# A change to a kernel

A Trainium2 kernel in raw Bass. Each change is traced through the code before it is run; then its result is given, and at the end why.

## The inputs

From the reference program:

~~~python
D_MODEL = 1024
BATCH = 1
SEQ = 512
DEPTH = 2
HEAD_DIM = 64
N_EVEN = (DEPTH + 1) // 2
N_ODD = DEPTH // 2
NORM_EPS = 1e-6
D_FF = ((8 * D_MODEL // 3 + 255) // 256) * 256
POOL_WINDOWS = (2, 4, 8, 16)
POOL_GROUPS = len(POOL_WINDOWS)
POOL_WIDTH = D_MODEL // 4
POOL_GC = POOL_WIDTH // POOL_GROUPS
ATTN_Q_HEADS = (3 * D_MODEL // 4) // HEAD_DIM
ATTN_KV_HEADS = ATTN_Q_HEADS // 3
GQA_GROUP = ATTN_Q_HEADS // ATTN_KV_HEADS
WINDOW = 128
ATTN_BLOCK = 128
ROPE_THETA = 10000.0
EVEN_IN = POOL_WIDTH + (ATTN_Q_HEADS + 2 * ATTN_KV_HEADS) * HEAD_DIM
EVEN_MIX = POOL_WIDTH + ATTN_Q_HEADS * HEAD_DIM
CONV_CH = D_MODEL // 2
CONV_K = 31
SSM_INNER = D_MODEL
SSM_HEAD_DIM = 64
SSM_HEADS = SSM_INNER // SSM_HEAD_DIM
SSM_GROUPS = 4
SSM_STATE = 128
SSM_CONV = 4
SSM_CHUNK = 128
SSM_XBC = SSM_INNER + 2 * SSM_GROUPS * SSM_STATE
ODD_IN = 2 * CONV_CH + SSM_INNER + SSM_XBC + 2 * SSM_HEADS
ODD_MIX = CONV_CH + SSM_INNER
GRID_W = 64
Q_BLOCK = 128
EPS = 1e-6
def setup_inputs(seed=0):
    out = dict(first_inputs(seed))
    for name, value in second_inputs(seed + 1).items():
        if name != "x":
            out[name + "_2"] = value
    return out
def setup_inputs(seed=0):
    import zlib
    import numpy as np
    out = dict(_drawn_inputs(seed))
    spreads = {}
    factors = {'ev_sink': 8.0,
     'cv_ln_b': 4.383,
     'ssm_conv_b': 2.782,
     'q_norm_g_2': 7.412,
     'k_norm_g_2': 7.501,
     'q_a_norm_g_2': 5.779}
    for name, (base, spread) in spreads.items():
        noise = np.random.default_rng([zlib.crc32(name.encode()), seed]).standard_normal(out[name].shape)
        drawn = base * np.exp(spread * noise) if base else spread * noise
        out[name] = jnp.asarray(drawn.astype(out[name].dtype))
    for name, factor in factors.items():
        out[name] = (out[name] * factor).astype(out[name].dtype)
    return out
~~~

## The kernel

This version passes the check below. Parts that the changes do not touch are left out, as marked.

~~~python
from collections import namedtuple
from contextlib import ExitStack
import concourse.bass as bass
import numpy as np
from concourse import mybir
P = 128
S = 512
D = 1024
KD = D // P
F = 2816
NF = F // P
EPS = 1e-6
RING = 6
AHEAD = 5
HALF = S // 2
# ... lines 16 to 19 left out
FIRST_PHASE, AFTER_MIXER, AFTER_MLP = range(3)
PIECES = 4
PIECE = 256
OPEN, WHOLE = 3, 2
FIRST = OPEN + WHOLE
SUM_K, FACTOR_K = 0, 4
ACCS = 5
STAT, SPREAD = 5, 6
# ... lines 28 to 34 stand in the diff
DONE_ORDER = [("b11", 0), ("t1", 0), ("t1", 1), ("b11", 1)] + DOWN_BLOCKS[4:]
OPERAND = {1: "b11", 5: "t1", 3: "b22", 6: "t2", 7: "t3", 2: "b21", 4: "t4"}
QUARTERS = ("b11", "t3", "b22", "b21")
# ... lines 38 to 43 stand in the diff
                     2: (("split", "t1", 0), ("sum", "t1", 1), ("sum", "t2", 1)), 1: (("split", "t1", 1), ("sum", "t3", 1))}}
MADE = ("t1", "t2", "t4")
SUMS = [("t1", 0), ("t2", 0), ("t3", 0), ("t1", 1), ("t2", 1), ("t3", 1), ("t4", 0), ("t4", 1)]
SPLITS_T = [("t1", 0), ("t1", 1), ("t2", 0), ("t2", 1), ("t4", 0), ("t4", 1)]
HD = 64
NEG = -1e30
POOL_W, Q_HEADS, KV_HEADS = 256, 12, 4
EVEN_PAIRS = [(0, 3), (1, 4), (2, 5), (6, 9), (7, 10), (8, 11)]
EVEN_ORDER = [("lin", 0), ("lin", 1), ("lin", 2), ("lin", 3), ("lin", 4), ("rot", 2), ("rot", 3)]
# ... lines 53 to 55 left out
CONV_K, CONV_T = 31, 4
SSM_K = 4
SH, SG, SN = 16, 4, 128
ODD_LINS = 2 * CONV_T + 16 + 1 + 8
STEPS_AT = 6
LOG_TERMS = 7
WEIGHTS, LAG = 10, 6
QR, KR = 3, 2
RAWS = 5
QK = 96
# ... lines 66 to 69 left out
class Counts:
    def __init__(self):
        self.blocks = 0
        self.tiles = 0
        self.hidden = 0
        self.sums = 0
        self.squares = 0
        self.norms = 0
# ... lines 78 to 82 left out
        self.chunks = 0
        self.marks = {}
    def at(self, name):
        return self.marks.get(name, 0)
    def copy(self):
        k = Counts()
        k.blocks, k.tiles, k.hidden, k.sums, k.squares = self.blocks, self.tiles, self.hidden, self.sums, self.squares
        k.norms, k.xr, k.xn, k.units, k.heads = self.norms, self.xr, self.xn, self.units, self.heads
        k.rounded, k.chunks = self.rounded, self.chunks
        k.marks = dict(self.marks)
# ... lines 93 to 108 stand in the diff
    def step(self, ins):
        self.n += 1
        ins.then_inc(self.sem, 1)
        return self.n
    def link(self, ins):
        self.eng.wait_ge(self.sem, self.step(ins))
def build(nc, t, stop=99):
    with ExitStack() as ctx:
        def sb(name, shape, dt=F32):
            return ctx.enter_context(nc.sbuf_tensor(name, shape, dt))
        def sem(name):
            return ctx.enter_context(nc.semaphore(name))
        def over(under, *tensors):
            with ExitStack() as same:
                return [same.enter_context(nc.sbuf_tensor(name, shape, dt)) for name, shape, dt in tensors]
# ... lines 124 to 127 left out
        xh = sb("xh", [P, KD, S], F32R)
        xl = sb("xl", [P, KD, S], F32R)
# ... lines 130 to 137 left out
        tok = sb("tok", [P, 4, 6])
# ... lines 139 to 145 left out
        factor = sqsum[:]
        sig, h = work[:, 0:2, :], work[:, 2:6, :]
        s_raw = tmp[:].rearrange("p a s -> p (a s)")[:, 0:3 * HALF]
# ... lines 149 to 152 left out
        e_tab, e_wg, e_small, e_nsink, e_mask, e_ident, _, e_pw, e_u, e_a, e_qk, e_v, m_hi, m_lo = over(
# ... lines 154 to 163 left out
        o_tab, o_small, o_a, o_r, o_dt, o_nr, o_mask, identb, o_r3, o_part, o_pick, _, o_x, o_b, o_c, o_xt, o_z, o_g, o_cv = over(
            "hh", *odd_fixed, ("o_xt", [P, 4, D], F32), ("o_z", [P, KD, S], F32), ("o_g", [P, CONV_T, S], F32),
            ("o_cv", [P, CONV_T, S], F32))
        y_lo, _, z_hi, g_hi = over("hh", *[(n + "_", s, d) for n, s, d in odd_fixed[:-2]], ("y_lo", [P, 2, SG, S], F32R),
# ... lines 168 to 175 left out
        b_tab, b_small, c_hi, c_lo, b_qk, b_va, b_rot, _, b_qn, b_qr, b_kn, b_kr, b_vb = over(
# ... lines 177 to 181 left out
        qk_lo, _, qn_lo, _, kn_lo = over("hh", *[(n + "_l", s, d) for n, s, d in tab2 + head2], ("qk_lo", [P, RAWS, S], F32R),
# ... lines 183 to 189 left out
        hidden = [("ph", [P, 8, S], F32R), ("pl", [P, 8, S], F32R), ("sh", [P, 4, 3 * HALF], F32R), ("sl", [P, 4, 3 * HALF], F32R)]
        ph, pl, sh, sl, extra_lo, y_tok = over("hh", *hidden, ("extra_lo", [P, 7, 1024], F32R), ("y_tok", [P, 4, D], F32))
# ... lines 192 to 196 left out
        with ExitStack() as same:
            same.enter_context(nc.psum_tensor("below", [P, 6, S], F32))
            sum_bank = same.enter_context(nc.psum_tensor("sum_bank", [P, 2 * S], F32))
        bank = [ctx.enter_context(nc.psum_tensor(f"bank{i}", [P, S], F32)) for i in range(8)]
# ... lines 201 to 204 left out
        blocks_done, acc_drained = sem("blocks_done"), sem("acc_drained")
        silu_done, pair_rounded, pair_split = sem("silu_done"), sem("pair_rounded"), sem("pair_split")
        pair_summed, w_summed, w_split = sem("pair_summed"), sem("w_summed"), sem("w_split")
        product_done, product_read = sem("product_done"), sem("product_read")
        tok_squared, tok_std, tok_rstd, tok_scaled, tok_halved, y_turned = (
# ... lines 210 to 215 left out
        h_ready = sem("h_ready")
        rstd_ready, spread_ready = sem("rstd_ready"), sem("spread_ready")
# ... lines 218 to 247 left out
        block = ctx.enter_context(nc.Block())
        widths, done, lo_slot, hi_slot, nth_load, lo_before, hi_before, pooled_up_to, not_before, parts_of = ([] for _ in range(10))
        def block_done(g):
            return done[g]
# ... lines 252 to 255 left out
        def drained(n):
            return ACCS + n + 1
# ... lines 258 to 260 left out
        def raw_of(g, cols):
            slot = lo_slot[g]
            return w_raw[:, slot, cols] if slot < RING else extra_raw[:, slot - RING, cols] if slot < LO_SLOTS - 1 else seventh_raw[:, cols]
# ... lines 264 to 269 left out
        def whole(g):
            return slice(0, widths[g])
        def load(sp, g, src):
            need = max(0 if lo_before[g] is None else block_done(lo_before[g]), not_before[g])
            if need:
                sp.wait_ge(blocks_done, need)
            sp.dma_start(raw_of(g, slice(0, src.shape[1])), src).then_inc(w_loaded[lo_slot[g]], 16)
        def loaded(eng, g):
            eng.wait_ge(w_loaded[lo_slot[g]], 16 * nth_load[g])
# ... lines 279 to 302 left out
        def round_ahead(act, g):
            round_to(act, g + AHEAD + 1)
        def rest_block(pool, g):
            name, b, sums, _ = parts_of[g] or (None, 0, 0, 0)
# ... lines 307 to 312 left out
            for at in range(0, widths[g], PIECE):
                part = slice(at, min(at + PIECE, widths[g]))
                ins = pool.tensor_tensor(lo_of(g, part), raw_of(g, part), hi_of(g, part).bitcast(F32), ALU.subtract)
# ... lines 316 to 324 left out
        def products(pe, out, g, hi, lo, first, last):
            for k in range(len(hi)):
                mm = three(pe, out, g, k, hi[k], lo[k], first and k == 0, last and k == len(hi) - 1)
            mm.then_inc(blocks_done, 1)
        def sum_squares(pe, src, first, mean=0, to=STAT):
# ... lines 330 to 333 left out
        def spread(pe, c, to=SPREAD):
            pe.wait_ge(rstd_ready, c.norms + 1)
            for n in range(4):
                mm = pe.transpose(bank[to][:, n * P:(n + 1) * P], stat[:, 1, n:n + 1].to_broadcast([P, P]), ident[:])
            mm.then_inc(spread_ready, 1)
        def std(act, c, n, source=STAT):
            act.wait_ge(squares_summed, c.squares + n)
            act.activation(stat[:, 0, 0:4], bank[source][:, 0:4], ACT.Sqrt, bias=EPS).then_inc(std_ready, 1)
# ... lines 342 to 348 stand in the diff
            for n in (2 * h, 2 * h + 1):
                tok = slice(n * P, (n + 1) * P)
                pe.matmul(bank[STAT][:, n:n + 1], sqsum[:, tok], meancol[:, 0:1], start=n == 0, stop=False,
                          skip_group_check=True)
                mm = pe.matmul(bank[STAT][:, n:n + 1], sq[:, 1, tok], meancol[:, 0:1], start=False, stop=True,
                               skip_group_check=True)
            mm.then_inc(squares_summed, 1)
        def post_spread_pe(pe, e, h):
            pe.wait_ge(rstd_ready, e.norms + 1 + h)
# ... lines 358 to 360 left out
            mm.then_inc(spread_ready, 1)
# ... lines 362 to 402 left out
        def grow_dve(dve, ch, e, gain, y, low):
# ... lines 404 to 406 left out
            def scaled(i):
                h, k = divmod(i, KD)
                if i % KD == 0:
                    dve.wait_ge(spread_ready, e.norms + 1 + h)
# ... lines 411 to 416 left out
            for i in range(2 * KD):
# ... lines 418 to 423 left out
                if i == 5:
                    post_rstd_dve(dve, e, 1)
                    dve.wait_ge(acc_drained, drained(e.tiles - 1))
                if i + 1 < 2 * KD:
                    scaled(i + 1)
                for j in lows(i):
# ... lines 430 to 436 stand in the diff
            def low(i):
                h, k = divmod(i, KD)
                dve.wait_ge(xh_ready, c.xn + i + 1)
                dve.scalar_tensor_tensor(out=xl[:, k, half(h)], in0=x[:, k, half(h)], scalar=gains[:, gain, k:k + 1],
                                         in1=xh[:, k, half(h)].bitcast(F32), op0=ALU.mult, op1=ALU.subtract)\
                   .then_inc(xl_ready, 1)
            if mode == FIRST_PHASE:
                for i in range(2 * KD):
                    low(i)
            elif mode == AFTER_MIXER:
                grow_dve(dve, ch, e, *prev, low)
            else:
                turn_dve(dve, e, *prev, low)
            dve.wait_ge(x_squared, c.at("sq") + 2 * KD)
            for k in range(1, KD):
                ins = dve.tensor_tensor(sqsum[:], work[:, 0, :] if k == 1 else sqsum[:], work[:, k, :], ALU.add)
                if k < KD - 1:
# ... lines 454 to 460 stand in the diff
            first = mode == FIRST_PHASE
            if mode == AFTER_MIXER:
                tail_square_act(act, c, e, 0)
                post_std_act(act, e, 0)
                post_end(c)
# ... lines 466 to 469 left out
            for i in range(2 * KD):
# ... lines 471 to 477 left out
                act.activation(work[:, k, half(h)], x[:, k, half(h)], ACT.Square).then_inc(x_squared, 1)
# ... lines 479 to 498 left out
        def pre_pe(pe, e, mode, opened):
            B, T = e.blocks, e.tiles
# ... lines 501 to 508 left out
            def high(i, tiles):
                h, k = divmod(i, KD)
                for j in tiles:
                    out, cols = bank[(T + j) % ACCS][:, half(h)], slice(k * P, (k + 1) * P)
                    pe.matmul(out, hi_of(B + j, cols), xh[:, k, half(h)], start=k == 0, stop=False)
                    pe.matmul(out, lo_of(B + j, cols), xh[:, k, half(h)], start=False, stop=False)
            def low(i, tiles):
                h, k = divmod(i, KD)
                pe.wait_ge(xl_ready, c.xn + i + 1)
                for j in tiles:
                    out, cols = bank[(T + j) % ACCS][:, half(h)], slice(k * P, (k + 1) * P)
# ... lines 520 to 557 left out
        def pre_end(c, mode):
            if mode == AFTER_MIXER:
                post_end(c)
            if mode != FIRST_PHASE:
                c.xr += 2 * KD
            if mode == AFTER_MLP:
                c.add("turned", 8)
                c.add("tok", 4)
            c.norms += 1
            c.add("std", 1)
            c.add("sq", 2 * KD)
            c.add("xadd", 1)
            c.squares += 1
            c.xn += 2 * KD
        def squares_pool(pool, ch, src, which, ready, done=None):
            for k in which:
# ... lines 574 to 578 left out
                ins = pool.tensor_tensor(sqsum[:], sqsum[:], sq[:, k % 2, :], ALU.add)
# ... lines 580 to 626 left out
        def row_act(act, e, q, g, t):
            n, row = 2 * e.at("tok") + 4 * g, 2 * g + t
            junk = tmp[:].rearrange("p a s -> p (a s)")
            if t == 0:
                act.wait_ge(*read_wait(q, 7, g))
                act.activation(junk[:, 0:S], y_tok[:, row + 1, S:D], ACT.Square, accum_out=tok[:, row + 1, 0:1]).then_inc(tok_squared, 1)
                act.wait_ge(tok_squared, n + 1)
                act.activation(tok[:, row + 1, 1:2], tok[:, row + 1, 0:1], ACT.Identity, bias=EPS, scale=1.0 / D).then_inc(tok_squared, 1)
                act.wait_ge(*read_wait(q, 6, g))
                act.wait_ge(*read_wait(q, 2, g))
                act.activation(junk, y_tok[:, row, :], ACT.Square, accum_out=tok[:, row, 0:1]).then_inc(tok_squared, 1)
                act.wait_ge(tok_squared, n + 3)
                act.activation(tok[:, row, 2:3], tok[:, row, 0:1], ACT.Sqrt, bias=EPS, scale=1.0 / D).then_inc(tok_std, 1)
            else:
                act.wait_ge(*read_wait(q, 4, g))
                act.activation(junk[:, 0:S], y_tok[:, row, 0:S], ACT.Square, accum_out=tok[:, row, 3:4]).then_inc(tok_squared, 1)
                act.wait_ge(tok_squared, n + 4)
                act.activation(tok[:, row, 2:3], tok[:, row, 3:4], ACT.Sqrt, bias=tok[:, row, 1:2], scale=1.0 / D).then_inc(tok_std, 1)
        def row_dve(dve, e, g, t):
            n, row = e.at("tok") + 2 * g + t + 1, 2 * g + t
            dve.wait_ge(tok_std, n)
# ... lines 648 to 654 stand in the diff
            cols = slice(0, S if t else D)
            act.activation(y_tok[:, row, cols], y_tok[:, row, cols], ACT.Copy, scale=tok[:, row, 4:5]).then_inc(tok_scaled, 1)
        def turn_bank(n):
            return bank[(6, 7, 5)[n % 3]]
        def turn_pe(pe, e, n):
            h, q = divmod(n, 4)
            if q == 0:
                pe.wait_ge(tok_scaled, e.at("tok") + 2 * h + 2)
                pe.wait_ge(tok_halved, e.at("tok") // 2 + h + 1)
# ... lines 664 to 670 left out
        def turn_dve(dve, e, gain, late, low):
            late(2)
            for i in range(2 * KD):
# ... lines 674 to 679 left out
                    row_dve(dve, e, 1, 0)
                if i == 3:
                    late(4)
                if i == 5:
                    row_dve(dve, e, 1, 1)
                for j in lows(i):
# ... lines 686 to 696 stand in the diff
            c.chunks += len(PARTS[kind])
            c.hidden += sum(PARTS[kind])
            if kind == "ffn":
                c.add("silu", sum(PARTS[kind]))
        def drains(final):
            tail = [(7, 0), (2, 0), (4, 0), (7, 1), (2, 1), (4, 1)] if final else [(7, 0), (7, 1), (2, 0), (2, 1), (4, 0), (4, 1)]
# ... lines 703 to 710 left out
        def read_count(q, prod, g):
            kept = [item for item in drains(q.final) if item[0] in (5, 1, 6, 7) or item == (2, 0)]
            return len(kept) * q.chunk + kept.index((prod, g)) + 1
        def read_wait(q, prod, g):
            if prod in (3, 4) or (prod, g) == (2, 1):
                return acc_drained, drained(q.out + out_tile(q.final, prod, g))
            return product_read, read_count(q, prod, g)
        def operand(q, name, b):
            return q.down + DOWN_BLOCKS.index((name, b))
        def in_chunk(q, order, item):
            return len(order) * q.chunk + order.index(item) + 1
# ... lines 722 to 733 stand in the diff
                                quarter(name, b)
                    elif j == q.ups - 3:
# ... lines 736 to 741 stand in the diff
                    for b in range(2):
                        quarter("b21", b)
                f += q.ups
        def stationary(prod, j, g):
            if prod in (5, 6, 3):
                at = (5, 6, 3).index(prod) * HALF + g * P
# ... lines 748 to 751 left out
        def down_pe(pe, q, turn):
            head = q.pairs - 1
            steps = [(prod, g, range(head)) for prod in (1, 5) for g in range(2)]
            steps += [(prod, g, (head,)) for prod in (5, 1) for g in range(2)]
            steps += [(prod, g, range(q.pairs)) for prod, g in drains(q.final)[4:]]
            waited = set()
            pe.wait_ge(pair_split, 2 * (q.pair + head))
            for n, (prod, g, js) in enumerate(steps):
                name, out = OPERAND[prod], out_bank(q, prod, g)
                if n == 4:
                    pe.wait_ge(pair_split, 2 * (q.pair + q.pairs))
                if prod in (1, 5, 2) and js[0] == 0 and out_tile(q.final, prod, g) is not None:
                    pe.wait_ge(acc_drained, acc_free(q.out + out_tile(q.final, prod, g)))
                if prod in (3, 6, 7, 4):
                    pe.wait_ge(product_read, read_count(q, {3: 5, 6: 1, 7: 6, 4: 7}[prod], g))
                for j in js:
                    b = j // 2
                    block = operand(q, name, b)
                    if (name, b) not in waited:
                        waited.add((name, b))
                        if name in MADE:
# ... lines 773 to 779 stand in the diff
                    hi, lo = stationary(prod, j, g)
                    opens, ends = prod in (1, 5, 2) and j == 0, j == head
                    pe.matmul(out[:], hi, hi_of(block, cols), start=opens, stop=False, skip_group_check=True)
                    pe.matmul(out[:], hi, lo_of(block, cols), start=False, stop=False, skip_group_check=True)
                    mm = pe.matmul(out[:], lo, hi_of(block, cols), start=False, stop=ends, skip_group_check=True)
                    if g == 1 and (ends or j % 2 == 1):
                        mm.then_inc(blocks_done, 1)
                    elif g == 0 and ends:
                        mm.then_inc(product_done, 1)
            if turn:
# ... lines 790 to 858 stand in the diff
                dve.wait_ge(w_rounded, g + 1)
                if name == "t1":
                    slot_free(dve, g)
                elif name == "t2":
                    dve.wait_ge(w_summed, in_chunk(q, SUMS, ("t4", b)))
                src = sum_bank[:, cols] if name == "t1" else raw_of(g, cols)
                dve.tensor_tensor(lo_of(g, cols), src, hi_of(g, cols).bitcast(F32), ALU.subtract).then_inc(w_split, 1)
            def drain(q, prod, g):
                row, half_m = {1: (0, 0), 2: (0, 0), 3: (0, 1), 6: (0, 1), 5: (1, 1), 7: (1, 1), 4: (1, 0)}[prod]
                to = y_tok[:, 2 * g + row, half_m * S:(half_m + 1) * S]
                if g:
                    dve.wait_ge(blocks_done, block_done(operand(q, OPERAND[prod], 1)))
                else:
                    dve.wait_ge(product_done, 7 * q.chunk + [p for p, s in drains(q.final) if s == 0].index(prod) + 1)
                src = out_bank(q, prod, g)[:]
                if (g, row, half_m) in last:
                    dve.wait_ge(*last[g, row, half_m])
                    ins = dve.tensor_tensor(to, to, src, ALU.add)
                else:
                    ins = dve.tensor_copy(to, src)
                last[g, row, half_m] = read_wait(q, prod, g)
                ins.then_inc(last[g, row, half_m][0], 1)
            def pair_sums(pair, j):
                at = pair % 2 * 2
                zero, one = (h[:, at + k, :].rearrange("p (g t q) -> p g t q", g=2, t=2) for k in range(2))
                s1, s2, s4 = (s_raw[:, k * HALF:(k + 1) * HALF].rearrange("p (g q) -> p g q", g=2) for k in range(3))
                if pair:
                    dve.wait_ge(pair_split, 2 * pair)
                dve.tensor_tensor(s1, zero[:, :, 1, :], one[:, :, 1, :], ALU.add).then_inc(pair_summed, 1)
                dve.wait_ge(pair_summed, 4 * pair + 1)
                dve.tensor_tensor(zero[:, :, 1, :], zero[:, :, 0, :], zero[:, :, 1, :], ALU.subtract).then_inc(pair_summed, 1)
                dve.tensor_tensor(s2, s1, zero[:, :, 0, :], ALU.subtract).then_inc(pair_summed, 1)
                dve.wait_ge(pair_summed, 4 * pair + 3)
                dve.tensor_tensor(s4, one[:, :, 0, :], s2, ALU.subtract).then_inc(pair_summed, 1)
                dve.wait_ge(pair_rounded, 2 * pair + 1)
                dve.tensor_tensor(pl[:, 2 * j:2 * j + 2, :], h[:, at:at + 2, :], ph[:, 2 * j:2 * j + 2, :].bitcast(F32), ALU.subtract)\
# ... lines 895 to 929 stand in the diff
                for n, (prod, g) in enumerate(order):
                    if q.final and n >= 11:
                        break
                    if n == 4:
                        split(q, "t2", 0)
# ... lines 935 to 941 left out
                    drain(q, prod, g)
            row_dve(dve, c, 0, 1)
            drain(q, 7, 1)
            return lambda prod: drain(q, prod, 1)
        def stream_sp(sp, g, arr, n, at=None, then=None):
# ... lines 947 to 953 left out
        def xs_of(hi, lo, n, first=0):
            return [hi[:, first + k, :] for k in range(n)], [lo[:, first + k, :] for k in range(n)]
# ... lines 956 to 960 left out
        def project(pe, c, tile, parts):
            pe.wait_ge(acc_drained, acc_free(tile))
            for b, (hi, lo) in enumerate(parts):
                products(pe, bank[tile % ACCS][:], take_block(pe, c), hi, lo, b == 0, b == len(parts) - 1)
        def y_begin(dve, ch):
            ch.link(dve.memset(sqsum[:], 0.0))
        def out_pe(pe, c, e, parts, first=0):
# ... lines 968 to 979 left out
        def out_dve(dve, ch, c, nblk, g0, y, first=0):
# ... lines 981 to 986 left out
        def attend_pe(pe, c, units, turned, fill, early=()):
# ... lines 988 to 1049 left out
        def attend_dve(dve, ch, c, units, turned, early=()):
# ... lines 1051 to 1133 left out
        def even_units():
            units = []
            for j, pair in enumerate(EVEN_PAIRS):
                keys = pair[0] // 3 // 2
                for n in range(NB):
                    lo, hi = max(n - 1, 0), min(n + 1, NB - 1)
                    halves = (slice(0, HD), slice(HD, P))
                    units.append(dict(
                        passes=[((e_qk[half, 2 + j, n * P:(n + 1) * P], e_qk[half, keys, lo * P:(hi + 1) * P]),) for half in halves],
                        split=None,
# ... lines 1144 to 1168 left out
        def even_pe(pe, c, e):
# ... lines 1170 to 1195 left out
            B, T = c.blocks + 12, c.tiles + len(EVEN_ORDER)
# ... lines 1197 to 2054 left out
        def mix2_act(act, c, layer):
# ... lines 2056 to 2094 left out
            def round_latent(j):
                src, _, at, to = LATENTS[j]
# ... lines 2097 to 2129 left out
        def mix2_dve(dve, ch, c):
            T, B, L = c.tiles, c.blocks, c.at("tables")
# ... lines 2132 to 2135 left out
            for kind, i in ORDER2:
                if kind == "add":
                    first, many = (0, QR) if i == CQ else (QR, KR)
                    dve.wait_ge(x_squared, c.at("sq") + first + many)
                    for q in range(first + 1, first + many):
                        ins = dve.tensor_tensor(b_sq(first), b_sq(first), b_sq(q), ALU.add)
# ... lines 2142 to 2194 left out
                elif kind in ("rot", "rotkr", "rotup"):
                    side, rots = side + 1, rots + 1
                    dst, _ = rotated_tile(kind, i)
# ... lines 2198 to 2252 left out
        PHASES = [("ffn", 0), ("even", 0), ("ffn", 1), ("ffn", 2), ("odd", 0), ("ffn", 3),
                  ("mix2", 0), ("ffn2", 0), ("mix2", 1), ("ffn2", 1)][:stop]
        def plan():
# ... lines 2256 to 2276 left out
                lo_user[lo] = hi_user[hi] = g
            for kind, _ in PHASES:
                if kind not in PARTS:
                    for width in {"even": [1024] * 20, "odd": [1024] * ODD_LINS + [1024, 512] * KD, "mix2": mix2_blocks()}[kind]:
                        add(width)
# ... lines 2282 to 2290 stand in the diff
                        if p == 0 and slot is not None:
                            open_at = start + FIRST if kind == "ffn" or slot == LO_SLOTS - 1 else start
                        add(S * min(2, nf // 2 - 2 * b), (name, b, summed, split), slot, EXTRA_HI.get((name, b)) if final else None,
                            name not in MADE, name not in MADE, open_at,
                            first - 1 if final and (name, b) in EXTRA_HI else None)
# ... lines 2296 to 2300 left out
        ROWS = {("ffn", 0): 0, ("even", 0): 2, ("ffn", 1): 4, ("ffn", 2): 6, ("odd", 0): 8, ("ffn", 3): 10,
                ("mix2", 0): 12, ("ffn2", 0): 14, ("mix2", 1): 16, ("ffn2", 1): 18}
        END = {"even": even_end, "odd": odd_end, "mix2": mix2_end}
        MODES = [FIRST_PHASE] + [AFTER_MLP if kind in PARTS else AFTER_MIXER for kind, _ in PHASES[:-1]]
# ... lines 2305 to 2312 left out
        def _(sp):
# ... lines 2314 to 2332 left out
        def _(pool):
# ... lines 2334 to 2361 left out
        def _(pe):
# ... lines 2363 to 2382 left out
        def _(act):
# ... lines 2384 to 2408 left out
        def _(dve):
            c = Counts()
            ch = Chain(dve, dve_step)
            dve.sem_inc(acc_drained, ACCS)
# ... lines 2413 to 2419 left out
            for r in (1, 5, 7, 11):
                ch.link(dve.tensor_scalar(gains[:, r, :], gains[:, r, :], 0.5, None, ALU.mult))
            dve.wait_ge(w_rounded, 2)
            for at in (0, S):
                ins = dve.tensor_tensor(w_lo[:, 1, at:at + S], w_raw[:, 1, at:at + S], w_hi[:, 1, at:at + S].bitcast(F32), ALU.subtract)
# ... lines 2425 to 2431 stand in the diff
                elif kind == "even":
                    even_dve(dve, ch, c)
                elif kind == "odd":
                    odd_dve(dve, ch, c)
                else:
                    mix2_dve(dve, ch, c)
                c = ended(kind, c)
                prev = ROWS[kind, i] + 1, late if kind in PARTS else o_y if kind == "odd" else y
# ... lines 2440 to 2443 left out
def quarters_of(w, parts):
    blocks, base = [], 0
    for n in parts:
        for b in range(2):
            pairs = range(2 * b, min(2 * b + 2, n // 2))
# ... lines 2449 to 2466 left out
def rotation(n, width, first=0):
# ... lines 2468 to 2472 left out
def second_table():
    f = np.float32
    row, col = np.repeat(np.arange(S // 64), 64).astype(f), np.tile(np.arange(64), S // 64).astype(f)
# ... lines 2476 to 2483 left out
def lay_out(a):
    r = {}
    r["x"] = np.ascontiguousarray(a["x"][0].T.reshape(KD, P, S).transpose(1, 0, 2))
    gate, up, down = a["ffn_w_gate"], a["ffn_w_up"], a["ffn_w_down"]
# ... lines 2488 to 2510 left out
    pairs = np.concatenate([np.arange(P) + P * i + cc * j for i in range(CONV_T) for j in range(2)])
# ... lines 2512 to 2524 left out
    back = (np.arange(P) >= SH)[:, None]
# ... lines 2526 to 2528 left out
    ins, ups, kvs, gates, outs, smalls, fup, fdown = ([] for _ in range(8))
    for i in range(2):
# ... lines 2531 to 2533 left out
        up = a["w_q_up_2"][i].reshape(QR * P, 8, QK)
# ... lines 2535 to 2543 left out
        smalls.append(np.concatenate([np.tile(a["q_norm_g_2"][i], 2)[:, None], np.tile(a["k_norm_g_2"][i], 2)[:, None],
# ... lines 2545 to 2548 left out
    for name, parts in (("b_in", ins), ("b_up", ups), ("b_kv", kvs), ("b_gates", gates), ("b_out", outs),
                        ("b_small", smalls), ("b_ffn_up", fup), ("b_ffn_down", fdown)):
# ... lines 2551 to 2563 left out
~~~

## The check

Each version is built for the chip and then run in the instruction-level simulator with its race detector on. The run must end, and the outputs must be finite and agree with the reference within bounds. A version can fail by a data race, a semaphore race, a deadlock, NaN or inf, wrong values, a read of memory that it has not written, or a refusal by the build. The simulator fills memory that was never written with NaN and refuses most reads of bytes that still belong to an earlier tile. The race detector takes semaphore waits and drains, with what follows from them, as order. Queue order serves between TensorE's matmuls and transposes, except in the row-tile case below; on another engine it does not order a compute instruction's write after an earlier compute instruction's read, whatever the distance. It also counts as data races, when nothing orders them, two engines on one PSUM bank and 32-partition quadrant, reads included; two matmuls from different row tiles of one tiling mode into one bank and quadrant; and two Pool instructions in which different Q7 cores both read or both write the same 16 partitions, the cores being counted from each operand's start partition. A wait on an engine's compute instruction covers its earlier compute instructions. Most reads of SBUF or PSUM bytes last written under another tensor's name are refused, padding included.

## Change 1, to the kernel above

~~~diff
--- before.py
+++ after.py
@@ -28,7 +28,7 @@
 TURNED, HEADS = 5, (4, 7)
 BEHIND = 3
 F2 = 4096
-PARTS = {"ffn": (8, 8, 6), "ffn2": (8, 8, 8, 8)}
+PARTS = {"ffn": (8, 6, 8), "ffn2": (8, 8, 8, 8)}
 WIDE = {"ffn": 2, "ffn2": 1}
 OPERANDS = ("b11", "t1", "b22", "t2", "t3", "b21", "t4")
 DOWN_BLOCKS = [(name, b) for name in OPERANDS for b in range(2)]
@@ -38,6 +38,7 @@
 EXTRA = {("t2", 0): 6, ("t2", 1): 7, ("t3", 0): 8, ("t3", 1): 9, ("b22", 0): 10, ("b22", 1): 11, ("b21", 0): 12, ("b21", 1): 13}
 EXTRA_HI = {("b22", 0): 6, ("b22", 1): 7, ("t2", 0): 8, ("t2", 1): 9, ("t3", 0): 10, ("t3", 1): 11, ("b21", 0): 12, ("b21", 1): 13}
 LO_SLOTS = RING + len(EXTRA)
+EARLY_SUMS = (("t1", 0), ("t2", 0), ("t3", 0))
 PREPARED = {"ffn": {2: (("sum", "t1", 0), ("sum", "t2", 0), ("sum", "t3", 0)),
                     1: (("split", "t1", 0), ("sum", "t1", 1), ("sum", "t2", 1))},
             "ffn2": {4: (("sum", "t1", 0), ("sum", "t2", 0)), 3: (("sum", "t3", 0),),
@@ -93,16 +94,23 @@
         return k
     def add(self, name, n):
         self.marks[name] = self.at(name) + n
-class Part(namedtuple("Part", "nf ups up tile pair chunk first final")):
+class Part(namedtuple("Part", "nf ups skip lead early early_tile up tile pair chunk first final")):
     @property
     def pairs(self):
         return self.nf // 2
     @property
+    def wide(self):
+        return self.ups // self.nf
+    @property
     def down(self):
-        return self.up + self.ups
+        return self.up + self.ups - self.skip + self.lead
     @property
     def out(self):
-        return self.tile + self.ups
+        return self.tile + self.ups - self.skip + self.lead
+    def block(self, j):
+        return self.early + j if j < self.skip else self.up + j - self.skip
+    def acc(self, j):
+        return self.early_tile + j if j < self.skip else self.tile + j - self.skip
 class Chain:
     def __init__(self, eng, sem):
         self.eng, self.sem, self.n = eng, sem, 0
@@ -342,7 +350,6 @@
         def rstd(dve, c):
             dve.wait_ge(std_ready, c.at("std") + 1)
             dve.reciprocal(stat[:, 1, 0:4], stat[:, 0, 0:4]).then_inc(rstd_ready, 1)
-            dve.wait_ge(spread_ready, c.norms + 1)
         def post_sums_pe(pe, e, h):
             pe.wait_ge(sum_used, 2 + e.sums)
             pe.wait_ge(y_squared, e.at("ysq") - 1 + h)
@@ -430,7 +437,7 @@
                     low(j)
         def lows(i):
             return [j for j in (i - 1, i) if j >= 0 and (j < i) == (j % KD < KD - 1)]
-        def pre_dve(dve, ch, e, gain, mode, prev):
+        def pre_dve(dve, ch, e, gain, mode, prev, early):
             c = e.copy()
             if mode == AFTER_MIXER:
                 post_end(c)
@@ -454,7 +461,13 @@
                     ch.link(ins)
                 else:
                     ins.then_inc(x_added, 1)
+            if early is not None:
+                sum_dve(dve, early, *EARLY_SUMS[0])
             rstd(dve, c)
+            if early is not None:
+                for item in EARLY_SUMS[1:]:
+                    sum_dve(dve, early, *item)
+            dve.wait_ge(spread_ready, c.norms + 1)
             ch.link(dve.tensor_copy(factor, bank[SPREAD][:]))
         def pre_act(act, e, gain, mode, ends=None):
             c, L = e.copy(), e.blocks
@@ -648,7 +661,8 @@
             dve.reciprocal(tok[:, row, 4:5], tok[:, row, 2:3]).then_inc(tok_rstd, 1)
             if t:
                 dve.wait_ge(tok_rstd, n)
-                dve.tensor_scalar(y_tok[:, row, S:D], y_tok[:, row, S:D], tok[:, row, 4:5], None, ALU.mult).then_inc(tok_halved, 1)
+                dve.tensor_tensor(y_tok[:, row, S:D], y_tok[:, row, S:D], tok[:, row, 4:5].to_broadcast([P, S]), ALU.mult)\
+                    .then_inc(tok_halved, 1)
         def scale_row_act(act, e, g, t):
             row = 2 * g + t
             act.wait_ge(tok_rstd, e.at("tok") + row + 1)
@@ -686,11 +700,21 @@
                     low(j)
         def parts(kind, c):
             found, at, tile, pair = [], c.blocks, c.tiles, c.hidden // 2
+            early = early_tile = skip = 0
             for p, nf in enumerate(PARTS[kind]):
-                ups = nf * WIDE[kind]
-                found.append(Part(nf, ups, at, tile, pair, c.chunks + p, p == 0, p == len(PARTS[kind]) - 1))
-                at, tile, pair = at + ups + len(DOWN_BLOCKS), tile + ups + ACCS, pair + nf // 2
+                final = p == len(PARTS[kind]) - 1
+                q = Part(nf, nf * WIDE[kind], skip, 0 if final else WIDE[kind], early, early_tile, at, tile, pair, c.chunks + p,
+                         p == 0, final)
+                found.append(q)
+                skip, early, early_tile = q.lead, q.down - q.lead, q.out - q.lead
+                at, tile, pair = q.down + len(DOWN_BLOCKS), q.out + ACCS, pair + q.pairs
             return found
+        def steps_of(found):
+            for p, q in enumerate(found):
+                hidden = [(q, n) for n in range(q.skip // q.wide, q.nf)]
+                if not q.final:
+                    hidden.append((found[p + 1], 0))
+                yield q, hidden
         def mlp_end(c, kind):
             last = parts(kind, c)[-1]
             c.blocks, c.tiles = last.down + len(DOWN_BLOCKS), last.out + ACCS
@@ -722,12 +746,13 @@
         def mlp_sp(sp, c, kind, i):
             up, down = (t["ffn_up"], t["ffn_down"]) if kind == "ffn" else (t["b_ffn_up"], t["b_ffn_down"])
             f = 0
-            for p, q in enumerate(parts(kind, c)):
+            found = parts(kind, c)
+            for p, q in enumerate(found):
                 def quarter(name, b):
                     g = operand(q, name, b)
                     load(sp, g, down[i, 8 * p + 4 * b + QUARTERS.index(name)][:, whole(g)])
-                for j in range(q.ups):
-                    load(sp, q.up + j, up[i, f + j])
+                for j in range(q.skip, q.ups):
+                    load(sp, q.block(j), up[i, f + j])
                     if kind == "ffn":
                         for back, name, b in ((6, "t3", 0), (6, "b22", 0), (4, "t3", 1), (4, "b22", 1), (2, "b21", 0), (2, "b21", 1)):
                             if j == q.ups - back:
@@ -736,6 +761,8 @@
                         for b in range(2):
                             quarter("t3", b)
                             quarter("b22", b)
+                for j in range(q.lead):
+                    load(sp, found[p + 1].block(j), up[i, f + q.ups + j])
                 for b in range(2):
                     quarter("b11", b)
                 if kind == "ffn2":
@@ -773,7 +800,7 @@
                             pe.wait_ge(w_split, in_chunk(q, SPLITS_T, (name, b)))
                         else:
                             pe.wait_ge(w_rest, rest_done(block))
-                    if turn and (prod, g) == (2, 1) and j == head:
+                    if turn and (prod, g) == (4, 1) and j == 0:
                         for m in range(3):
                             turn(m)
                     cols = slice(j % 2 * S, (j % 2 + 1) * S)
@@ -790,69 +817,83 @@
                 turn(3)
         def mlp_pe(pe, c, e, kind):
             k = Counts()
-            for q in parts(kind, c):
-                for j in range(FIRST if q.first else 0, q.ups):
-                    k.blocks = q.up + j
-                    project(pe, k, q.tile + j, [xs_of(xh, xl, KD)])
+            found = parts(kind, c)
+            for p, q in enumerate(found):
+                ups = [(q, j) for j in range(FIRST if q.first else q.skip, q.ups)] + [(found[p + 1], j) for j in range(q.lead)]
+                for r, j in ups:
+                    k.blocks = r.block(j)
+                    project(pe, k, r.acc(j), [xs_of(xh, xl, KD)])
                 down_pe(pe, q, (lambda n: turn_pe(pe, e, n)) if q.final else None)
+        def pairs_at(q, r, n):
+            if r is not q:
+                return ()
+            if q.first and q.wide == 1:
+                return {3: (0,), 4: (1,), 6: (2,), 7: (3,)}.get(n, ())
+            return (n // 2,) if n % 2 else ()
         def mlp_act(act, c, e, kind):
             hn = c.hidden
-            for q in parts(kind, c):
-                for n in range(q.nf):
-                    for j in range(WIDE[kind] * n, WIDE[kind] * (n + 1)):
-                        round_ahead(act, q.up + j)
-                    act.wait_ge(acc_drained, drained(q.tile + WIDE[kind] * n))
-                    if kind == "ffn":
-                        act.activation(sig[:, n % 2, :], sig[:, n % 2, :], ACT.Silu).then_inc(silu_done, 1)
-                    else:
-                        if hn >= 4:
-                            act.wait_ge(pair_split, 2 * (hn // 2 - 1))
-                        act.activation(h[:, hn % 4, :], sig[:, n % 2, :], ACT.Square).then_inc(h_ready, 1)
+            def root(q, n):
+                for j in range(q.wide * n, q.wide * (n + 1)):
+                    round_ahead(act, q.block(j))
+                act.wait_ge(acc_drained, drained(q.acc(q.wide * n)))
+                if kind == "ffn":
+                    act.activation(sig[:, hn % 2, :], sig[:, hn % 2, :], ACT.Silu).then_inc(silu_done, 1)
+                else:
+                    if hn >= 4:
+                        act.wait_ge(pair_split, 2 * (hn // 2 - 1))
+                    act.activation(h[:, hn % 4, :], sig[:, hn % 2, :], ACT.Square).then_inc(h_ready, 1)
+            def round_pair(q, j):
+                pair = q.pair + j
+                at = pair % 2 * 2
+                act.wait_ge(pair_summed, 4 * pair + 2)
+                act.activation(ph[:, 2 * j:2 * j + 2, :], h[:, at:at + 2, :], ACT.Copy).then_inc(pair_rounded, 1)
+                act.wait_ge(pair_summed, 4 * pair + 4)
+                act.activation(sh[:, j, :], s_raw, ACT.Copy).then_inc(pair_rounded, 1)
+            for q, hidden in steps_of(parts(kind, c)):
+                for r, n in hidden:
+                    root(r, n)
                     hn += 1
-                    if n % 2:
-                        pair, j = q.pair + n // 2, n // 2
-                        at = pair % 2 * 2
-                        act.wait_ge(pair_summed, 4 * pair + 2)
-                        act.activation(ph[:, 2 * j:2 * j + 2, :], h[:, at:at + 2, :], ACT.Copy).then_inc(pair_rounded, 1)
-                        act.wait_ge(pair_summed, 4 * pair + 4)
-                        act.activation(sh[:, j, :], s_raw, ACT.Copy).then_inc(pair_rounded, 1)
+                    for j in pairs_at(q, r, n):
+                        round_pair(q, j)
                 round_to(act, q.down + len(DOWN_BLOCKS) + 4)
             load_sqrt(act)
             for t in range(2):
                 row_act(act, e, q, 0, t)
                 scale_row_act(act, e, 0, t)
             return q
+        def sum_dve(dve, q, name, b):
+            g = operand(q, name, b)
+            cols = whole(g)
+            if name == "t1":
+                loaded(dve, operand(q, "b11", b))
+                loaded(dve, operand(q, "t3", b))
+                if b:
+                    dve.wait_ge(w_summed, in_chunk(q, SUMS, ("t2", 0)))
+                    dve.wait_ge(w_split, in_chunk(q, SPLITS_T, ("t1", 0)))
+                elif q.chunk:
+                    dve.wait_ge(w_split, len(SPLITS_T) * q.chunk)
+                out, one, two = sum_bank[:, cols], raw_of(operand(q, "t3", b), cols), raw_of(operand(q, "b11", b), cols)
+            elif name == "t2":
+                loaded(dve, operand(q, "b22", b))
+                dve.wait_ge(w_summed, in_chunk(q, SUMS, ("t1", b)))
+                slot_free(dve, g)
+                out, one, two = raw_of(g, cols), raw_of(operand(q, "b22", b), cols), sum_bank[:, cols]
+            elif name == "t3":
+                out, one, two = raw_of(g, cols), raw_of(operand(q, "b22", b), cols), raw_of(g, cols)
+            else:
+                loaded(dve, operand(q, "b21", b))
+                dve.wait_ge(w_summed, in_chunk(q, SUMS, ("t2", b)))
+                slot_free(dve, g)
+                out, one, two = raw_of(g, cols), raw_of(operand(q, "b21", b), cols), raw_of(operand(q, "t2", b), cols)
+            dve.tensor_tensor(out, one, two, ALU.subtract).then_inc(w_summed, 1)
+        def slot_free(eng, g):
+            if lo_before[g] is not None:
+                eng.wait_ge(blocks_done, block_done(lo_before[g]))
         def mlp_dve(dve, c, kind):
             hn = c.hidden
             last = {}
             def summed(q, name, b):
-                g = operand(q, name, b)
-                cols = whole(g)
-                if name == "t1":
-                    loaded(dve, operand(q, "b11", b))
-                    loaded(dve, operand(q, "t3", b))
-                    if b:
-                        dve.wait_ge(w_summed, in_chunk(q, SUMS, ("t2", 0)))
-                        dve.wait_ge(w_split, in_chunk(q, SPLITS_T, ("t1", 0)))
-                    elif q.chunk:
-                        dve.wait_ge(w_split, len(SPLITS_T) * q.chunk)
-                    out, one, two = sum_bank[:, cols], raw_of(operand(q, "t3", b), cols), raw_of(operand(q, "b11", b), cols)
-                elif name == "t2":
-                    loaded(dve, operand(q, "b22", b))
-                    dve.wait_ge(w_summed, in_chunk(q, SUMS, ("t1", b)))
-                    slot_free(dve, g)
-                    out, one, two = raw_of(g, cols), raw_of(operand(q, "b22", b), cols), sum_bank[:, cols]
-                elif name == "t3":
-                    out, one, two = raw_of(g, cols), raw_of(operand(q, "b22", b), cols), raw_of(g, cols)
-                else:
-                    loaded(dve, operand(q, "b21", b))
-                    dve.wait_ge(w_summed, in_chunk(q, SUMS, ("t2", b)))
-                    slot_free(dve, g)
-                    out, one, two = raw_of(g, cols), raw_of(operand(q, "b21", b), cols), raw_of(operand(q, "t2", b), cols)
-                dve.tensor_tensor(out, one, two, ALU.subtract).then_inc(w_summed, 1)
-            def slot_free(eng, g):
-                if lo_before[g] is not None:
-                    eng.wait_ge(blocks_done, block_done(lo_before[g]))
+                sum_dve(dve, q, name, b)
             def split(q, name, b):
                 g = operand(q, name, b)
                 cols = whole(g)
@@ -895,35 +936,39 @@
                     .then_inc(pair_split, 1)
                 dve.wait_ge(pair_rounded, 2 * pair + 2)
                 dve.tensor_tensor(sl[:, j, :], s_raw, sh[:, j, :].bitcast(F32), ALU.subtract).then_inc(pair_split, 1)
-            for q in parts(kind, c):
-                B, T = q.up, q.tile
-                for n in range(q.nf):
-                    if kind == "ffn":
-                        if n == q.nf - 1:
-                            split(q, "t1", 1)
-                            summed(q, "t3", 1)
-                        dve.wait_ge(blocks_done, block_done(B + 2 * n))
-                        if hn >= 2:
-                            dve.wait_ge(h_ready, hn - 1)
-                        dve.tensor_tensor(sig[:, n % 2, :], bank[(T + 2 * n) % ACCS][:], factor, ALU.mult).then_inc(acc_drained, 1)
-                        dve.wait_ge(blocks_done, block_done(B + 2 * n + 1))
-                        if hn >= 4:
-                            dve.wait_ge(pair_split, 2 * (hn // 2 - 1))
-                        dve.tensor_tensor(h[:, hn % 4, :], bank[(T + 2 * n + 1) % ACCS][:], factor, ALU.mult).then_inc(acc_drained, 1)
-                        dve.wait_ge(silu_done, c.at("silu") + hn - c.hidden + 1)
-                        dve.wait_ge(acc_drained, drained(T + 2 * n + 1))
-                        dve.tensor_tensor(h[:, hn % 4, :], h[:, hn % 4, :], sig[:, n % 2, :], ALU.mult).then_inc(h_ready, 1)
-                    else:
-                        dve.wait_ge(blocks_done, block_done(B + n))
+            def drain_up(q, n):
+                if kind == "ffn":
+                    dve.wait_ge(blocks_done, block_done(q.block(2 * n)))
+                    if hn >= 2:
                         dve.wait_ge(h_ready, hn - 1)
-                        dve.scalar_tensor_tensor(out=sig[:, n % 2, :], in0=bank[(T + n) % ACCS][:], scalar=0.0,
-                                                 in1=factor, op0=ALU.max, op1=ALU.mult).then_inc(acc_drained, 1)
+                    dve.tensor_tensor(sig[:, hn % 2, :], bank[q.acc(2 * n) % ACCS][:], factor, ALU.mult).then_inc(acc_drained, 1)
+                    dve.wait_ge(blocks_done, block_done(q.block(2 * n + 1)))
+                    if hn >= 4:
+                        dve.wait_ge(pair_split, 2 * (hn // 2 - 1))
+                    dve.tensor_tensor(h[:, hn % 4, :], bank[q.acc(2 * n + 1) % ACCS][:], factor, ALU.mult).then_inc(acc_drained, 1)
+                    dve.wait_ge(silu_done, c.at("silu") + hn - c.hidden + 1)
+                    dve.wait_ge(acc_drained, drained(q.acc(2 * n + 1)))
+                    dve.tensor_tensor(h[:, hn % 4, :], h[:, hn % 4, :], sig[:, hn % 2, :], ALU.mult).then_inc(h_ready, 1)
+                else:
+                    dve.wait_ge(blocks_done, block_done(q.block(n)))
+                    dve.wait_ge(h_ready, hn - 1)
+                    dve.scalar_tensor_tensor(out=sig[:, hn % 2, :], in0=bank[q.acc(n) % ACCS][:], scalar=0.0,
+                                             in1=factor, op0=ALU.max, op1=ALU.mult).then_inc(acc_drained, 1)
+            for q, hidden in steps_of(parts(kind, c)):
+                for at, (r, n) in enumerate(hidden):
+                    back = len(hidden) - 1 - at
+                    if back == 0 and kind == "ffn":
+                        split(q, "t1", 1)
+                        summed(q, "t3", 1)
+                    drain_up(r, n)
                     hn += 1
-                    if n % 2:
-                        dve.wait_ge(h_ready, hn)
-                        pair_sums(q.pair + n // 2, n // 2)
-                    for what, name, b in PREPARED[kind].get(q.nf - 1 - n, ()):
-                        (summed if what == "sum" else split)(q, name, b)
+                    early = EARLY_SUMS if q.first and kind == "ffn2" else ()
+                    for what, name, b in PREPARED[kind].get(back, ()):
+                        if (name, b) not in early or what == "split":
+                            (summed if what == "sum" else split)(q, name, b)
+                    for j in pairs_at(q, r, n):
+                        dve.wait_ge(h_ready, 2 * (q.pair + j + 1))
+                        pair_sums(q.pair + j, j)
                 summed(q, "t4", 0)
                 summed(q, "t4", 1)
                 order = drains(q.final)
@@ -2282,9 +2327,10 @@
                     continue
                 start = len(widths)
                 for p, nf in enumerate(PARTS[kind]):
-                    for _ in range(nf * WIDE[kind]):
+                    final = p == len(PARTS[kind]) - 1
+                    for _ in range((nf + (p == 0) - final) * WIDE[kind]):
                         add(1024)
-                    first, final = len(widths), p == len(PARTS[kind]) - 1
+                    first = len(widths)
                     for name, b in DOWN_BLOCKS:
                         slot = EXTRA.get((name, b))
                         open_at = 0
@@ -2425,7 +2471,9 @@
             ins.then_inc(second_rest, 1)
             prev = None
             for n, (kind, i) in enumerate(PHASES):
-                pre_dve(dve, ch, c, ROWS[kind, i], MODES[n], prev)
+                after = c.copy()
+                pre_end(after, MODES[n])
+                pre_dve(dve, ch, c, ROWS[kind, i], MODES[n], prev, parts(kind, after)[0] if kind == "ffn2" else None)
                 pre_end(c, MODES[n])
                 if kind in PARTS:
                     late = mlp_dve(dve, c, kind)
~~~

### Trace

1. The diff, hunk by hunk.
 - `PARTS["ffn"]` goes from (8, 8, 6) to (8, 6, 8). `EARLY_SUMS` is new.
 - `Part` gains `skip`, `lead`, `early`, `early_tile`, `block(j)` and `acc(j)`. The first hidden unit of the next part now precedes this part's down blocks.
 - `rstd` loses its wait on `spread_ready`. `pre_dve` takes `early`, places `sum_dve` calls around `rstd`, then waits.
 - `row_dve` uses `tensor_tensor` with a broadcast `tok` column in place of `tensor_scalar`.
 - `parts`, `steps_of`, `mlp_sp`, `mlp_pe` and `mlp_act` follow the new block order. In `down_pe` the three turns move from (2, 1) at `head` to (4, 1) at `j == 0`.
 - `pairs_at` delays pairs in the first ffn2 part. `sum_dve` and `slot_free` are hoisted. `mlp_dve` is reordered, and `sig` is indexed by `hn`.
 - The plan counts `(nf + (p == 0) - final) * WIDE[kind]` up blocks. The DVE main passes `parts(kind, after)[0]` for ffn2.

2. Do block numbers agree between the plan and `Part`? For ffn the plan adds 9·2 = 18, then 6·2 = 12, then 7·2 = 14 up blocks. `down` is `up + 16 - 0 + 2`, `up + 12 - 2 + 2` and `up + 16 - 2 + 0`, that is 18, 12 and 14. For ffn2 with four 8s the plan gives 9, 8, 8, 7, and `down` gives the same. `early = q.down - q.lead` is the first lead block. `early_tile = q.out - q.lead` is its accumulator. These agree.

3. Are accumulators drained in tile order? `steps_of` appends `(found[p + 1], 0)` last. DVE therefore drains the lead tiles before the output drains, and PE projects them before `down_pe`. `acc_drained` counts stay monotone.

4. Can the delayed pairs of ffn2 lose an `h` slot? Hidden units before ffn2 total 4·22 = 88, so hn starts at a multiple of 4 and pair 44 uses slots 0 and 1.
 - Pair 0 is made after n=3. Unit 4 rewrites slot 0 and waits `pair_split` for pair 0.
 - Unit 6 waits for pair 1, made at n=4. The lead unit waits for pair 2, made at n=6.
 - ACT calls `round_pair` at the same points. Pair 3 comes at n=7. No slot is overwritten early, and no cycle appears.

5. Can `split` ahead of `pair_sums` block against ACT?
 - First ffn part, back=1, n=7: ACT has called `round_ahead` up to `block(15) + 6` = up+21 exclusive. t1, 0 is up+20, which is included.
 - At back=0 the root of the lead unit reaches up+23, and t1, 1 is up+21.
 - First ffn2 part, back=2, n=6: it reaches up+12, and t1, 0 is up+11. These waits can be met.

6. Is the new `row_dve` operand legal? It has two SBUF inputs and an SBUF output, all on 128 partitions. `tok[:, row, 4:5]` is written by the reciprocal, which the `tok_rstd` wait covers. This closes.

7. Does the turn move harm? It now comes after every matmul of (2, 1) and before those of (4, 1), later than before by one matmul group. `out_bank` is left out, so the banks of (4, 1) cannot be compared with `turn_bank`. No fault is printed here.

8. Can the early t1 sum be reached? It waits for the loads of b11 and t3. In part 0 of ffn2, b11, 0 follows nine up blocks. With a ring of six and one ring slot per such block, it needs about up+3 to be done. That is one of the `FIRST` = 5 blocks that `mlp_pe` skips. Whether `pre_pe` finishes it before `spread` stands in left-out lines, so a cycle here is neither shown nor excluded.

9. Which PSUM does the early t1 sum use? `below` is `[P, 6, S]` fp32, six banks, and `sum_bank` `[P, 2 * S]` follows it. Both are released, and `bank0` to `bank7` are laid over the same memory. So `sum_bank` is banks 6 and 7. `STAT, SPREAD = 5, 6`. For part 0 of ffn2, b=0, the width is `S * min(2, 4 - 0)` = 1024, so t1 fills all of banks 6 and 7. The first half of `sum_bank` is `bank[SPREAD]`.

10. What happens to bank 6 in the new order? The DVE queue in `pre_dve` reads:
 - `sum_dve(dve, early, *EARLY_SUMS[0])` writes `sum_bank`, banks 6 and 7;
 - `rstd` increments `rstd_ready`;
 - (t2, 0) executes with `two = sum_bank[:, cols]`, reading banks 6 and 7;
 - (t3, 0) touches SBUF only;
 - then `dve.wait_ge(spread_ready, c.norms + 1)` and `tensor_copy(factor, bank[SPREAD][:])`.

 On PE, `spread` waits only for `pe.wait_ge(rstd_ready, c.norms + 1)`. It then transposes four times into `bank[to]`, 4·128 = 512 columns. The factor copy reads `bank[SPREAD]`, so `to` is 6.

11. Does anything order the t2 read before the transposes? The t2 sum signals `w_summed`, on which `spread` does not wait. `rstd_ready` comes from the reciprocal ahead of t2 in the queue. A wait on that instruction covers earlier DVE work, so the t1 write is ordered, but not the later t2 read. In the other direction, the DVE wait on `spread_ready` now comes after t2; before the change it stood inside `rstd`. PE writes and DVE reads on bank 6, all four quadrants, are unordered. The Trainium skill's PSUM page says two engines on one bank and quadrant at once raise a collision and are not arbitrated. This is a data race.

12. Would t1 survive even if t2 won? `split(q, "t1", 0)` later reads `src = sum_bank[:, cols]`, at back=2 of the same part. By then the transposes have replaced the first 512 columns with the spread factors, written under `bank6`. Nothing rewrites the sum, because `mlp_dve` skips items in `early` when `what` is "sum". That read would be refused for the foreign name, and otherwise its values would be wrong. Before the change, the t1 sum came after the factor copy, so bank 6 was free.

13. Weighing. The reordering of parts, pairs and tiles closes. Early sums occur only in ffn2, so the ffn phases do not meet the fault. In the first ffn2 prologue, the t2 read of bank 6 against the PE transposes is unordered on every schedule and comes first. The stale t1 read follows it. A cycle through unseen `pre_pe` lines is only possible. The expected failure is a data race on PSUM bank 6.

Verdict before the run: it fails with a data race (chance of passing: 4 in 100).

### Result

The version failed with a data race.

~~~text
PsumBankConflict: PSUM bank conflict (core 0): PE WRITE(bank6) and the earlier DVE READ(sum_bank) both use PSUM bank 6, partitions 0-31, and nothing orders them: the earlier instruction is DVE instruction #2096 and engine PE is only synchronized with DVE instructions through #2095.
Prior Instruction I-33337 : DVE TensorTensor wait:S[blocks_done]>=406 out=[dt.float32@extra_raw_set:[[7168, 128], [1, 1024]]] in=[dt.float32@extra_raw_set+4096:[[7168, 128], [1, 1024]], dt.float32@sum_bank_set:[[1024, 128], [1, 1024]]] op=AluOpType.subtract  update:S[w_summed]++1
Current Instruction I-17976 :  PE Matmult wait:S[rstd_ready]>=16 out=[dt.float32@bank6_set:[[512, 128], [1, 128]]] in=[dt.float32@ident_set:[[128, 128], [1, 128]], dt.float32@stat_set+48:[[96, 128], [0, 128]]] start_tensor_calc=True stop_tensor_calc=True is_transpose=True tile_size=(128, 128) tile_position=(0, 0) 
~~~

## Trying a fix

Steps 10 and 11 found it: DVE #2096 is the t2 sum reading `sum_bank`, the PE transpose writes `bank6` on `rstd_ready` 16, and PE's knowledge ends at #2095. The spread needs a bank outside `sum_bank`; `bank[STAT]`, already read by `std`, keeps the sums early and t1 intact.

~~~diff
--- before.py
+++ after.py
@@ -469,5 +469,5 @@
                     sum_dve(dve, early, *item)
             dve.wait_ge(spread_ready, c.norms + 1)
-            ch.link(dve.tensor_copy(factor, bank[SPREAD][:]))
+            ch.link(dve.tensor_copy(factor, bank[STAT if mode == AFTER_MIXER else SPREAD][:]))
         def pre_act(act, e, gain, mode, ends=None):
             c, L = e.copy(), e.blocks
@@ -510,5 +510,7 @@
             round_to(act, L + RING)
             std(act, c, 1)
-        def pre_pe(pe, e, mode, opened):
+        def pre_pe(pe, e, mode, opened, spread_to=spread):
+            def spread(pe, c):
+                spread_to(pe, c, STAT if mode == AFTER_MIXER else SPREAD)
             B, T = e.blocks, e.tiles
             c = e.copy()
~~~

After a mixer the transposes go to bank 5, behind ACT's `std` read through `std_ready` and `rstd_ready`; banks 6 and 7 keep t1 until its split. Later PE products follow the factor copy through `pair_split`. That `pre_pe` calls `spread` with its default bank is likely, but rests on left-out lines. The reordered ffn2 pairs have not yet run, so a hidden second fault is the main risk. Chance of passing: 77 in 100.

The patched version passed the check.

The run confirms that the race is gone, that `pre_pe` calls `spread` with its default bank, a guess at left-out lines, and that the reordered ffn2 parts pass; the patched version was not run on a chip. The patch cures the fault and keeps the early sums. It gives up no printed overlap. Its `mode == AFTER_MIXER` also moves the spread in two ffn phases that have no early sums.

## Why change 1 failed

The PSUM page's rule decides: accesses of two engines to one bank and quadrant need an order, whatever name the bank goes by. Before the change, `rstd` waited on `spread_ready`, and the sums came after the factor copy.

The kernel would also go wrong on a chip: the page says that such an overlap raises an error and is not arbitrated, and that colliding reads mostly get wrong data. Even without overlap, the transposes would have replaced half of t1 before its split.

The trace in hindsight. The forecast was right. Steps 9 to 11 decided it: bank 6 under both names, and `rstd_ready` signalled before the t2 read. Step 7's "one matmul group" holds only for the three matmuls of one j, not for the whole accumulation of (2, 1): before, the turns came at `j == head` of (2, 1), ahead of its last j; now they come at `j == 0` of (4, 1). Step 7's bank question rested on the left-out `out_bank`, and step 8's cycle on left-out `pre_pe` lines. The patched version keeps the moved turns and the early sums and passes, so neither stops it. The stale t1 read of step 12 was never reached: the failing run stopped at the race, and the patched version leaves t1 in place.

To carry over. When work is moved between a signal and the wait for its answer, check whether the moved instructions touch a PSUM bank and quadrant that the signalled engine then reads or writes, under any overlaid name and with nothing else to order the two, and whether data left there must outlive a write.
